# A change to a kernel

A Trainium2 kernel in Tile. Each change is traced through the code before it is run; then its result is given, and at the end why.

## The inputs

From the reference program:

~~~python
D_MODEL = 1024
BATCH = 1
SEQ = 512
DEPTH = 1
MIX_WIDTH = D_MODEL
DIFF_WIDTH = MIX_WIDTH // 2
GMLP_WIDTH = MIX_WIDTH - DIFF_WIDTH
DIFF_HEADS = 4
DIFF_HEAD_DIM = DIFF_WIDTH // (2 * DIFF_HEADS)
QK_WIDTH = DIFF_HEADS * DIFF_HEAD_DIM
GMLP_GROUPS = 8
GMLP_GROUP_DIM = GMLP_WIDTH // GMLP_GROUPS
CHUNK = 128
Q_BLOCK = 128
IN_WIDTH = 4 * QK_WIDTH + DIFF_WIDTH + 2 * GMLP_WIDTH
N_EXPERTS = 32
TOP_K = 4
D_FF = D_MODEL
SWIGLU_LIMIT = 7.0
SWIGLU_ALPHA = 1.702
EXPERT_BLOCK = 128
LN_EPS = 1e-5
DEEPNORM_ALPHA = (2.0 * DEPTH) ** 0.25
DEEPNORM_BETA = (8.0 * DEPTH) ** -0.25
kernel_name = "hybrid_diffattn_gmlp_moe_deepnorm"
_first_inputs = setup_inputs
_narrow_inputs = setup_inputs
~~~

The reference program's inputs, by name, type and shape:

~~~text
x: float32 [1, 512, 1024]
w_in: float32 [1, 1024, 2560]
lambda_q1: float32 [1, 64]
lambda_k1: float32 [1, 64]
lambda_q2: float32 [1, 64]
lambda_k2: float32 [1, 64]
subln_g: float32 [1, 128]
gmlp_ln_g: float32 [1, 512]
gmlp_ln_b: float32 [1, 512]
w_spatial: float32 [1, 8, 128, 128]
b_spatial: float32 [1, 8, 128]
w_o: float32 [1, 1024, 1024]
ln1_g: float32 [1, 1024]
ln1_b: float32 [1, 1024]
w_router: float32 [1, 1024, 32]
b_router: float32 [1, 32]
w_up: float32 [1, 32, 1024, 2048]
b_up: float32 [1, 32, 2048]
w_down: float32 [1, 32, 1024, 1024]
b_down: float32 [1, 32, 1024]
ln2_g: float32 [1, 1024]
ln2_b: float32 [1, 1024]
~~~

## The kernel

This version passes the check below. Parts that the changes do not touch are left out, as marked.

~~~python
import math
from contextlib import ExitStack
import concourse.bass as bass
from concourse import mybir
from concourse._compat import with_exitstack
from concourse.masks import make_identity
F32 = mybir.dt.float32
# ... lines 8 to 13 stand in the diff
PSUM = bass.MemoryType.PSUM
S = 512
D = 1024
NT = 4
KT = 8
NE = 32
ALPHA = 2.0 ** 0.25
EPS = 1e-5
# ... lines 22 to 27 left out
RAW_BUFS = 6
RING_N = 5
# ... lines 30 to 32 left out
RSQRT_SEED = float(0x5F3759DF - (1 << 22) + (1 << 30))
# ... lines 34 to 44 left out
        for _ in range(max(2, (len(stacked) + len(mid)) // k // 2)):
# ... lines 46 to 49 left out
def moe_layer(ctx, tc, x, w_in, lambda_q1, lambda_k1, lambda_q2, lambda_k2, subln_g, gmlp_ln_g,
# ... lines 51 to 54 left out
    psp = ctx.enter_context(tc.tile_pool(name="ps", bufs=1, space=PSUM))
    PG = psp.tile([128, 1024], F32, name="PG")
    PL = psp.tile([128, 1024], F32, name="PL")
    PD = psp.tile([128, 1024], F32, name="PD")
    X0 = psp.tile([128, 512], F32, name="X0")
    X1 = psp.tile([128, 512], F32, name="X1")
    xb = [X0, X1]
    count = {}
    def nxt(kind, n):
        count[kind] = count.get(kind, -1) + 1
        return count[kind] % n
    def xbank():
# ... lines 67 to 74 stand in the diff
            n *= v
        a = t[0:p, off:off + n]
        if len(shape) == 2:
            a = a.rearrange("p (a b) -> p a b", a=shape[0])
# ... lines 79 to 85 stand in the diff
    small = [0]
    def sm(*shape, p=128, dt=F32):
        n = 1
        for v in shape:
            n *= v
        o = small[0]
        small[0] += n
        assert small[0] <= SMALL_WORDS, small
        a = view(SM, o, *shape, p=p)
        return a if dt is F32 else a.bitcast(dt)
# ... lines 96 to 121 stand in the diff
    def load_part(g, j, parts):
        if g not in wraw:
            wraw[g] = view(raw_tile(), 0, 8, 512)
        n = 8 // parts
        nc.sync.dma_start(wraw[g][:, j * n:(j + 1) * n], win_v[:, j * n:(j + 1) * n, COL[g]:COL[g] + 512])
    def load_group(g, parts=2):
        for j in range(parts):
            load_part(g, j, parts)
    nc.sync.dma_start(xs[:, 0], x2[0:128])
    load_part("v", 0, 4)
    for i in range(1, NT):
# ... lines 133 to 140 stand in the diff
    ones = view(t_const, 128, 128)
    nc.gpsimd.memset(ones, 1.0)
    maskneg = view(t_const, 0, 128)
# ... lines 144 to 149 stand in the diff
    tri_str = view(t_const, 384, 128)
    nc.gpsimd.affine_select(out=tri_str, in_=ones, pattern=[[1, 128]], base=0,
                            channel_multiplier=-1, compare_op=OP.is_gt, fill=0.0)
    iota = words("iota", 128)
# ... lines 154 to 156 left out
    pcol = sm(1)
    nc.gpsimd.iota(pcol, pattern=[[0, 1]], base=0, channel_multiplier=1,
                   allow_small_or_imprecise_dtypes=True)
    xTh = view(BC, 0, 8, 512)
    xTl = view(BC, 4096, 8, 512)
    xs_v = xs.rearrange("p i (q k) -> p i q k", k=8)
    half_banks = [PD[:, 0:512], PD[:, 512:1024], X0, X1]
    for i in range(NT):
        ts_ = slice(i * 128, (i + 1) * 128)
        for hf in range(2):
            pt = half_banks[(2 * i + hf) % 4].rearrange("p (k t) -> p k t", k=4)
            for k in range(4):
# ... lines 169 to 186 stand in the diff
            for i in range(NT):
                ts_ = slice(i * 128, (i + 1) * 128)
                for kk in range(2):
                    kt = 2 * j + kk
                    nc.tensor.matmul(banks[i], xTh[:, kt, ts_], wh[:, kk], start=(kt == 0), stop=False)
                    nc.tensor.matmul(banks[i], xTh[:, kt, ts_], wl[:, kk], start=False, stop=False)
# ... lines 193 to 227 stand in the diff
    nc.vector.tensor_tensor(lprod[:, 1], lamv[:, 2], lamv[:, 3], op=OP.mult)
    nc.vector.tensor_reduce(lsum, lprod, axis=AX.X, op=OP.add)
    nc.scalar.activation(lsum, lsum, AF.Exp)
    nc.vector.scalar_tensor_tensor(nlam, lsum[:, 1:2], LAMBDA_INIT, lsum[:, 0:1],
# ... lines 232 to 377 stand in the diff
        if s == 0:
            return slice(FIXED_EXPERT, FIXED_EXPERT + 1)
        return bass.ds(nc.sync.value_load(eid[0:1, s:s + 1], min_val=0, max_val=NE - 1), 1)
    wu_l = w_up[0].rearrange("e (p k) f -> e p k f", p=128)
# ... lines 382 to 384 left out
    def load_up(e, part, heavy):
        raw = raw_tile()
        if heavy:
            dst = raw.rearrange("p (k g f) -> p k g f", k=8, g=2)
            for g in range(2):
                nc.sync.dma_start(dst[:, :, g], wu_h[e, :, :, g, part].rearrange("o p k f -> (o p) k f"))
        else:
            dst = raw.rearrange("p (k f) -> p k f", k=2)
            nc.sync.dma_start(dst, wu_l[e, :, part * 2:part * 2 + 2].rearrange("o p k f -> (o p) k f"))
        return raw
    def load_down(e, part, heavy):
        raw = raw_tile()
        if heavy:
            src = wd_h[e, :, :, part]
            dst = raw.rearrange("p (k f) -> p k f", k=8)
        else:
            src = wd_l[e, :, part * 4:part * 4 + 4]
# ... lines 402 to 409 stand in the diff
    st1 = sm(2, 6)
    mv1 = sm(2)
    nv1, rs1, t1 = sm(1), sm(1), sm(1)
    lg = view(t_r, 384, 2, 32)
    mx8 = sm(4, 8)
    ix8 = view(t_r, 448, 4, 8).bitcast(U32)
    nmx = sm(4)
    gs4 = sm(4)
    g4 = view(t_r, 480, 4, 4)
    idf = view(t_r, 496, 4, 4)
    t_k2 = words("k2", 1024)
# ... lines 421 to 424 left out
    G = view(t_r, 256, 4, 32)
    xrs = []
    for i in range(2):
        xrs.append(view(W, i * 1024, 1024))
# ... lines 429 to 444 stand in the diff
            nc.vector.bn_stats(st_[:, c], tv[:, c])
        nc.vector.bn_aggr(mv_, st_)
        nc.vector.tensor_scalar(nv_, mv_[:, 1:2], EPS, -0.5, op0=OP.add, op1=OP.mult)
        rsqrt(rs_, nv_, t_)
        nc.vector.scalar_tensor_tensor(t, t, mv_[:, 0:1], g, op0=OP.subtract, op1=OP.mult)
        nc.vector.scalar_tensor_tensor(t, t, rs_, b, op0=OP.mult, op1=OP.add)
    x1v = x1.rearrange("p i (q k) -> p i q k", k=8)
    def ln1_route(i, P):
        xr = xrs[i % 2]
        if i >= 2:
            nc.sync.dma_start(xr, x2[i * 128:(i + 1) * 128])
# ... lines 456 to 462 stand in the diff
                nc.tensor.transpose(tp[:, k], x1v[:, i, :, hf * 4 + k], ident)
            (nc.scalar.copy if hf == 0 else nc.vector.tensor_copy)(x1T[:, hf * 4:hf * 4 + 4], tp)
        lp = xbank()[:, 0:32]
        for k in range(KT):
            nc.tensor.matmul(lp, x1T[:, k], wr[:, k], start=(k == 0), stop=(k == 7))
        lgi = lg[:, i % 2]
        nc.vector.tensor_tensor(lgi, lp, brb, op=OP.add)
# ... lines 470 to 500 left out
    nc.vector.tensor_tensor(bmask[:, 0:3], bge[:, 0:3], bge[:, 1:4], op=OP.subtract)
    nc.vector.tensor_copy(bmask[:, 3:4], bge[:, 3:4])
    nc.vector.tensor_reduce(ecol, bge[:, 1:4], axis=AX.X, op=OP.add)
    nc.vector.scalar_tensor_tensor(ecol, ecol, -32.0, pcol, op0=OP.mult, op1=OP.add)
    for (dst, src) in ((ccol, ecol), (crow, e32)):
        nc.vector.tensor_scalar(dst, src, float(FIXED_EXPERT), 1e6, op0=OP.is_equal, op1=OP.mult)
        nc.vector.tensor_tensor(dst, dst, src, op=OP.subtract)
    cj = sm(1)
    ncj = sm(1)
    nc.vector.tensor_scalar_add(cj, pcol, float(S))
# ... lines 511 to 517 stand in the diff
        prev = P
    ln1_route(NT - 1, prev)
    for part in range(2, 4):
        raw_of[(0, "u", part)] = load_up(slot_expert(0), part, False)
    t_rt = raw_tile()
    rtn = [0]
    def rt(*shape, p=128):
        n = 1
        for v in shape:
# ... lines 527 to 534 left out
        rows = slice(b * 32, (b + 1) * 32)
# ... lines 536 to 543 left out
    def list_cols(lp, rows, dst=None):
# ... lines 545 to 590 left out
    nc.vector.tensor_reduce(rank, cmp_, axis=AX.X, op=OP.add)
# ... lines 592 to 617 left out
    tb = tokc.unsqueeze(2).to_broadcast([128, 4, 32])
# ... lines 619 to 622 left out
    nc.vector.scalar_tensor_tensor(R[:, :, :, 3], gsv, 1.0 / SWIGLU, R[:, :, :, 2].bitcast(F32),
                                   op0=OP.mult, op1=OP.subtract)
    onehot = words("p64", 32, F32R)
    nc.vector.tensor_copy(onehot, P4)
    heavy = [r for r in range(1, NE) if capacity(r) > 128]
    onehot_h = words("p64h", 2 * len(heavy), F32R).rearrange("p (g s) -> p g s", g=2)
# ... lines 629 to 635 stand in the diff
    nc.vector.tensor_scalar_add(braw[64:128], braw[64:128], 1.0)
    bup = words("bup", 1024, F32R)
    nc.scalar.copy(bup, braw)
    for b in (1, 3):
        rows = slice(b * 32, (b + 1) * 32)
        nc.vector.tensor_tensor(bup[rows], braw[rows], bup[rows].bitcast(F32), op=OP.subtract)
    oh = view(words("oh", 512, F32R), 0, 4, 128)
    t_xy = words("k2", 1024)
    ys.append(t_xy)
    def list_mask(s, blk, rows):
        for i in range(NT):
# ... lines 647 to 653 left out
    def transpose_half(dst, src, hf, rows):
        sv = src.rearrange("p (q k) -> p q k", k=8)
        tp = xbank()[:, 0:4 * rows].rearrange("p (k t) -> p k t", k=4)
# ... lines 657 to 673 left out
    class Slot:
        def __init__(self, s):
            self.s = s
            self.nblk = (capacity(s) + 127) // 128
            self.rows = capacity(s) // self.nblk
            self.stacked = self.rows <= 64
            self.down_psum = PD
            assert not self.stacked or self.rows == 64
            self.lists, self.xg, self.xT, self.aT, self.y = [], [], [], [], []
        def mask(self, b):
            list_mask(self.s, b, self.rows)
        def fetch(self, b):
            idx, gt, _ = list_rows(self.s, self.rows)
# ... lines 687 to 692 left out
        def t_a(self, b, hf):
            if hf == 0:
                self.aT.append(t_buf(self.rows))
            transpose_half(self.aT[b], act2[b][0:self.rows], hf, self.rows)
        def bias(self, P, gl, c0, start=True):
            ks = slice(gl * 64, gl * 64 + 64)
            nc.tensor.matmul(P, onehot[ks, self.s:self.s + 1].to_broadcast([64, self.rows]), bup[ks, c0:c0 + 512],
                             start=start, stop=False)
        def bias_h(self, P, gl, q):
            v = onehot_h[:, gl, self.s - heavy[0]:self.s - heavy[0] + 1].to_broadcast([128, self.rows])
            nc.tensor.matmul(P[:, gl * 256:gl * 256 + 256], v, bup[:, q * 256:q * 256 + 256], start=False, stop=False)
        def stacked_mm(self, P, T, k, hi, lo, first, last):
            both = T[:, k]
            for c in range(2):
# ... lines 707 to 721 stand in the diff
            def mm(*hl):
                for n, P in enumerate(Ps):
                    for c in range(2):
                        cs = slice(c * 512, (c + 1) * 512)
                        nc.tensor.matmul(P[0:64, cs], low_ident[64:128], hl[n][64:128, cs], start=False, stop=True)
            return copies, mm
        def act(self, q):
            if self.nblk == 1:
                r_ = slice(0, self.rows)
                return act2[0][r_], PG[r_], PL[r_]
            P = (PG, PL)[q % 2].rearrange("p (b n) -> p b n", b=2)
# ... lines 733 to 740 left out
        def out_a(self, hf):
# ... lines 742 to 744 left out
            else:
                if hf == 0:
                    self.y = [y_buf(), y_buf()]
                P = (PD, PL)[hf].rearrange("p (b n) -> p b n", b=2)
                for b in range(2):
                    nc.scalar.activation(self.y[b][:, hf * 512:hf * 512 + 512], P[:, b], AF.Copy,
                                         scale=self.lists[b][1])
# ... lines 752 to 754 left out
        def up_chunks(self):
            out_ = []
            if self.stacked:
                for kt in range(KT):
                    for gl in range(2):
                        def mm(hi, lo, kt=kt, gl=gl):
                            P = (PG, PL)[gl]
# ... lines 762 to 765 left out
                        def src(t, kt=kt, gl=gl):
# ... lines 767 to 769 left out
            elif self.nblk == 1:
                for kt in range(KT):
                    for gl in range(2):
                        P = (PG, PL)[gl][0:self.rows]
# ... lines 774 to 867 left out
    for hf in range(2):
# ... lines 869 to 872 left out
        P = (PD, PG, PL, PD)[i]
# ... lines 874 to 893 left out
    for (_, c0), (r1, c1) in zip(CAP_STEPS, CAP_STEPS[1:]):
# ... lines 895 to 899 left out
    nc.vector.tensor_reduce(nbc, gts, axis=AX.X, op=OP.add)
# ... lines 901 to 932 left out
    L = RING_N
# ... lines 934 to 936 left out
    def at(c, f, lead=L):
# ... lines 938 to 946 left out
        last = {}
# ... lines 948 to 963 left out
    for n, sl in enumerate(slots):
        nb = sl.nblk
        c0 = where[(n - 2, "u", 8 if nb == 1 else 2)] if n >= 2 else 0
# ... lines 967 to 987 left out
        for hf in range(nb):
# ... lines 989 to 994 left out
    def emit_splits(c, upto):
        while emitted[0] < min(upto, len(stream)):
            key, (part, src, shape, _), last = stream[emitted[0]]
            if key is None:
                if part > c:
                    return
                ready[emitted[0]] = src()
            else:
                ready[emitted[0]] = split_ring(src(raw_of[key + (part,)]), *shape)
            emitted[0] += 1
            if last:
# ... lines 1006 to 1011 stand in the diff
            emit_splits(c, c + 1)
            stream[c][1][3](*ready.pop(c))
            emit_splits(c + 1, limit(c + 1))
            for _, f in events.pop(c, []):
                f()
        for c in sorted(events):
            for _, f in events[c]:
                f()
    itm = sm(9)
# ... lines 1021 to 1029 left out
    with tc.For_i(0, trips, 1) as it:
# ... lines 1031 to 1053 left out
        def transposed(dst, src):
            sv = src.rearrange("p (q k) -> p q k", k=8)
            for hf in range(2):
                tp = xb[hf].rearrange("p (k t) -> p k t", k=4)
# ... lines 1058 to 1061 left out
        for c in range(4):
            P = (PG, PL)[c // 2][:, (c % 2) * 512:(c % 2) * 512 + 512]
# ... lines 1064 to 1070 left out
        nc.scalar.activation(sg, g, AF.Sigmoid, scale=SWIGLU)
# ... lines 1072 to 1080 left out
        nc.scalar.activation(y, PD, AF.Copy, scale=gt)
# ... lines 1082 to 1096 left out
def kernel(**inputs):
# ... lines 1098 to 1104 left out
    for name in _INS:
        a = _np.ascontiguousarray(inputs[name])
        arrays[f"in_{name}_dram"] = a
        args.append(nc.dram_tensor(f"in_{name}_dram", a.shape, _mybir.dt.from_np(a.dtype), kind="ExternalInput").ap())
    for i, (shape, dtype) in enumerate(_OUTS):
        dt = _mybir.dt.from_np(_np.dtype(dtype))
        args.append(nc.dram_tensor(f"out_{i}_dram", shape, dt, kind="ExternalOutput").ap())
# ... lines 1112 to 1116 left out
~~~

## The check

Each version is built for the chip and then run in the instruction-level simulator with its race detector on. The run must end, and the outputs must be finite and agree with the reference within bounds. A version can fail by a data race, a semaphore race, a deadlock, NaN or inf, wrong values, a read of memory that it has not written, or a refusal by the build. The simulator fills memory that was never written with NaN and refuses most reads of bytes that still belong to an earlier tile. Tile gives a tile its slot at its first write; tiles of one tag take their slots in the order in which the code first writes them, while other ready work may be reordered; a deadlock over slots is found when the kernel is built.

## Change 1, to the kernel above

~~~diff
--- before.py
+++ after.py
@@ -8,6 +8,7 @@
 F32R = mybir.dt.float32r
 I32 = mybir.dt.int32
 U32 = mybir.dt.uint32
+BF16 = mybir.dt.bfloat16
 AF = mybir.ActivationFunctionType
 OP = mybir.AluOpType
 AX = mybir.AxisListType
@@ -67,8 +68,9 @@
         return xb[nxt("x", 2)]
     def words(tag, n, dt=F32, bufs=1):
         return pool.tile([128, n], dt, tag=tag, bufs=bufs, name=f"{tag}_{nxt('tile', 1 << 30)}")
-    def raw_tile(dt=F32):
-        return words("raw", 4096, dt, bufs=RAW_BUFS)
+    def raw_tile(dt=F32, at=None):
+        j = nxt("raw", RAW_BUFS) if at is None else at
+        return words(f"raw{j}", 4096, dt)
     def view(t, off, *shape, p=128):
         n = 1
         for v in shape:
@@ -79,7 +81,7 @@
         elif len(shape) == 3:
             a = a.rearrange("p (a b c) -> p a b c", a=shape[0], b=shape[1])
         return a
-    ring = words("ring", RING_N * 2048, F32R)
+    ring = [words(f"ring{j}", 2048, F32R) for j in range(RING_N)]
     BC = words("bc", 8192, F32R)
     W = words("w", 6144)
     SM = words("small", SMALL_WORDS)
@@ -96,26 +98,36 @@
     def split_to(hi, lo, src, eng=nc.vector):
         nc.scalar.copy(hi, src)
         eng.tensor_tensor(lo, src, hi.bitcast(F32), op=OP.subtract)
+    ring_n = [3]
+    def ring_next():
+        return ring[nxt("ring", ring_n[0])]
+    def ring_new(j, dt=F32R):
+        ring[j] = words(f"ring{j}", 2048, dt)
+        return ring[j]
     def split_ring(src, *shape, eng=nc.vector):
-        o = nxt("ring", RING_N) * 2048
-        hi = view(ring, o, *shape)
-        lo = view(ring, o + 1024, *shape)
+        e = ring_next()
+        hi = view(e, 0, *shape)
+        lo = view(e, 1024, *shape)
         split_to(hi, lo, src, eng)
         return hi, lo
-    def rsqrt(y, nvh, t):
+    def rsqrt_steps(y, nvh, t):
         one = nvh.shape[-1] == 1
-        nc.vector.tensor_single_scalar(t.bitcast(I32), nvh.bitcast(I32), 1, op=OP.logical_shift_right)
-        nc.vector.tensor_scalar(y.bitcast(I32), t.bitcast(I32), -1.0, RSQRT_SEED, op0=OP.mult, op1=OP.add)
+        steps = [lambda: nc.vector.tensor_single_scalar(t.bitcast(I32), nvh.bitcast(I32), 1, op=OP.logical_shift_right),
+                 lambda: nc.vector.tensor_scalar(y.bitcast(I32), t.bitcast(I32), -1.0, RSQRT_SEED, op0=OP.mult,
+                                                 op1=OP.add)]
         for _ in range(3):
             if one:
-                nc.vector.scalar_tensor_tensor(t, y, nvh, y, op0=OP.mult, op1=OP.mult)
+                steps.append(lambda: nc.vector.scalar_tensor_tensor(t, y, nvh, y, op0=OP.mult, op1=OP.mult))
             else:
-                nc.vector.tensor_tensor(t, y, y, op=OP.mult)
-                nc.vector.tensor_tensor(t, t, nvh, op=OP.mult)
-            nc.vector.scalar_tensor_tensor(y, t, 1.5, y, op0=OP.add, op1=OP.mult)
+                steps.append(lambda: nc.vector.tensor_tensor(t, y, y, op=OP.mult))
+                steps.append(lambda: nc.vector.tensor_tensor(t, t, nvh, op=OP.mult))
+            steps.append(lambda: nc.vector.scalar_tensor_tensor(y, t, 1.5, y, op0=OP.add, op1=OP.mult))
+        return steps
+    def rsqrt(y, nvh, t):
+        for f in rsqrt_steps(y, nvh, t):
+            f()
     x2 = x[0]
     xs = view(raw_tile(), 0, 4, 1024)
-    t_hh = raw_tile()
     win_v = w_in[0].rearrange("(p k) f -> p k f", p=128)
     COL = {"q": 0, "k": 512, "v": 1024, "gu": 1536, "gv": 2048}
     wraw = {}
@@ -133,8 +145,27 @@
         nc.sync.dma_start(xs[:, i], x2[i * 128:(i + 1) * 128])
     for j in range(1, 4):
         load_part("v", j, 4)
+    load_group("gv")
+    gln = view(words("k2", 1024), 0, 2, 512)
+    nc.sync.dma_start(gln[:, 0], gmlp_ln_g.partition_broadcast(128))
+    nc.sync.dma_start(gln[:, 1], gmlp_ln_b.partition_broadcast(128))
+    t_lam = words("bup", 1024)
+    lamv = view(t_lam, 0, 4, 64)
+    for n, v in enumerate((lambda_q1, lambda_k1, lambda_q2, lambda_k2)):
+        nc.sync.dma_start(lamv[:, n], v.partition_broadcast(128))
+    gcol = sm(1)
+    nc.sync.dma_start(gcol, subln_g.rearrange("o e -> e o"))
+    bsp = sm(8)
+    nc.sync.dma_start(bsp, b_spatial[0].rearrange("g t -> t g"))
+    wsraw = view(W, 2048, 8, 128)
+    nc.sync.dma_start(wsraw, w_spatial[0].rearrange("g t s -> t g s"))
     load_group("q")
     load_group("k")
+    t_r = words("r", 512)
+    wr = view(t_r, 0, 8, 32)
+    nc.sync.dma_start(wr, w_router[0].rearrange("(p k) e -> p k e", p=128))
+    brb = sm(32)
+    nc.sync.dma_start(brb, b_router.partition_broadcast(128))
     ident = words("ident", 128)
     make_identity(nc, ident)
     t_const = words("oh", 512)
@@ -144,6 +175,10 @@
     nc.gpsimd.memset(maskneg, 0.0)
     nc.gpsimd.affine_select(out=maskneg, in_=maskneg, pattern=[[-1, 128]], base=0,
                             channel_multiplier=1, compare_op=OP.is_ge, fill=-1e30)
+    ident_b = words("lowid", 128, BF16)
+    nc.gpsimd.tensor_copy(ident_b, ident)
+    mask_b = words("zeros", 128, BF16)
+    nc.gpsimd.tensor_copy(mask_b, maskneg)
     tri_inc = view(t_const, 256, 128)
     nc.gpsimd.affine_select(out=tri_inc, in_=ones, pattern=[[1, 128]], base=0,
                             channel_multiplier=-1, compare_op=OP.is_ge, fill=0.0)
@@ -169,18 +204,16 @@
                 nc.tensor.transpose(pt[:, k], xs_v[:, i, :, hf * 4 + k], ident)
             ks = slice(hf * 4, hf * 4 + 4)
             split_to(xTh[:, ks, ts_], xTl[:, ks, ts_], pt)
-    def proj_T(g, banks):
-        for j in range(4):
-            wh, wl = split_ring(wraw[g][:, 2 * j:2 * j + 2], 2, 512)
-            for kk in range(2):
-                kt = 2 * j + kk
-                for c in range(4):
-                    cs = slice(c * 128, (c + 1) * 128)
-                    nc.tensor.matmul(banks[c], wh[:, kk, cs], xTh[:, kt], start=(kt == 0), stop=False)
-                    nc.tensor.matmul(banks[c], wh[:, kk, cs], xTl[:, kt], start=False, stop=False)
-                for c in range(4):
-                    cs = slice(c * 128, (c + 1) * 128)
-                    nc.tensor.matmul(banks[c], wl[:, kk, cs], xTh[:, kt], start=False, stop=(kt == 7))
+    def proj_T(g, c0, banks, j):
+        wv = wraw[g].rearrange("p k (c h f) -> p k h c f", c=2, h=2)
+        wh, wl = split_ring(wv[:, 2 * j:2 * j + 2, c0], 2, 2, 128)
+        for kk in range(2):
+            kt = 2 * j + kk
+            for c in range(2):
+                nc.tensor.matmul(banks[c], wh[:, kk, c], xTh[:, kt], start=(kt == 0), stop=False)
+                nc.tensor.matmul(banks[c], wh[:, kk, c], xTl[:, kt], start=False, stop=False)
+            for c in range(2):
+                nc.tensor.matmul(banks[c], wl[:, kk, c], xTh[:, kt], start=False, stop=(kt == 7))
     def proj_N(g, banks):
         for j in range(4):
             wh, wl = split_ring(wraw[g][:, 2 * j:2 * j + 2], 2, 512)
@@ -193,35 +226,11 @@
                     nc.tensor.matmul(banks[i], xTl[:, kt, ts_], wh[:, kk], start=False, stop=(kt == 7))
     gl_banks = [PG[:, 0:512], PG[:, 512:1024], PL[:, 0:512], PL[:, 512:1024]]
     proj_N("v", gl_banks)
-    t_v = raw_tile(F32R)
+    t_v = raw_tile(F32R, 5)
     vh, vl = view(t_v, 0, 4, 512), view(t_v, 2048, 4, 512)
     for i in range(NT):
         split_to(vh[:, i], vl[:, i], gl_banks[i])
-    proj_T("q", half_banks)
-    t_q = raw_tile(F32R)
-    qTh, qTl = view(t_q, 0, 4, 512), view(t_q, 2048, 4, 512)
-    for c in range(4):
-        split_to(qTh[:, c], qTl[:, c], half_banks[c])
-    lamv = view(t_hh, 0, 4, 64)
-    for n, v in enumerate((lambda_q1, lambda_k1, lambda_q2, lambda_k2)):
-        nc.sync.dma_start(lamv[:, n], v.partition_broadcast(128))
-    wsraw = view(t_hh, 256, 8, 128)
-    nc.sync.dma_start(wsraw, w_spatial[0].rearrange("g t s -> t g s"))
-    gcol = sm(1)
-    nc.sync.dma_start(gcol, subln_g.rearrange("o e -> e o"))
-    bsp = sm(8)
-    nc.sync.dma_start(bsp, b_spatial[0].rearrange("g t -> t g"))
-    t_r = words("r", 512)
-    wr = view(t_r, 0, 8, 32)
-    nc.sync.dma_start(wr, w_router[0].rearrange("(p k) e -> p k e", p=128))
-    brb = sm(32)
-    nc.sync.dma_start(brb, b_router.partition_broadcast(128))
-    proj_T("k", gl_banks)
-    t_k = raw_tile(F32R)
-    kTh, kTl = view(t_k, 0, 4, 512), view(t_k, 2048, 4, 512)
-    for c in range(4):
-        split_to(kTh[:, c], kTl[:, c], gl_banks[c])
-    lprod = view(t_hh, 2304, 2, 64)
+    lprod = view(t_lam, 256, 2, 64)
     lsum = sm(2)
     nlam = sm(1)
     nc.vector.tensor_tensor(lprod[:, 0], lamv[:, 0], lamv[:, 1], op=OP.mult)
@@ -232,146 +241,326 @@
                                    op0=OP.subtract, op1=OP.subtract)
     gcol8 = sm(1)
     nc.vector.tensor_scalar_mul(gcol8, gcol, 1.0 - LAMBDA_INIT)
-    t_ws = raw_tile(F32R)
-    wsTh = view(t_ws, 0, 8, 128)
-    wsTl = view(t_ws, 1024, 8, 128)
-    wsm = view(t_hh, 1280, 8, 128)
+    proj_N("gv", half_banks)
+    wsTh = view(ring[3], 0, 8, 128)
+    wsTl = view(ring[3], 1024, 8, 128)
+    wsm = view(W, 3072, 8, 128)
     for half in range(2):
-        pt = xbank().rearrange("p (g t) -> p g t", g=4)
+        pt = (PL[:, 0:512], PL[:, 512:1024])[half].rearrange("p (g t) -> p g t", g=4)
         for g in range(4):
             nc.tensor.transpose(pt[:, g], wsraw[:, half * 4 + g], ident)
         nc.vector.tensor_tensor(wsm[:, half * 4:half * 4 + 4], pt,
                                 tri_inc.unsqueeze(1).to_broadcast([128, 4, 128]), op=OP.mult)
     split_to(wsTh, wsTl, wsm)
-    t_a = raw_tile(F32R)
-    aTh, aTl = view(t_a, 0, 4, 512), view(t_a, 2048, 4, 512)
-    load_group("gv")
-    load_group("gu")
-    oT = view(W, 4096, 4, 512)
-    mx = sm(4, 2)
-    ssum = sm(4, 2)
-    rs = sm(4, 2)
-    def scores(h):
-        for i in range(NT):
-            n = (i + 1) * 128
-            rows = slice((h % 2) * 64, (h % 2) * 64 + 64)
-            sc = PD.rearrange("p (b n) -> p b n", b=2)
-            qs = slice(i * 128, (i + 1) * 128)
-            for b in range(2):
-                c = 2 * b + h // 2
-                nc.tensor.matmul(sc[:, b, 0:n], qTh[rows, c, qs], kTh[rows, c, 0:n], start=True, stop=False)
-                nc.tensor.matmul(sc[:, b, 0:n], qTh[rows, c, qs], kTl[rows, c, 0:n], start=False, stop=False)
-                nc.tensor.matmul(sc[:, b, 0:n], qTl[rows, c, qs], kTh[rows, c, 0:n], start=False, stop=True)
-            nc.vector.tensor_tensor(sc[:, :, n - 128:n], sc[:, :, n - 128:n],
-                                    maskneg.unsqueeze(1).to_broadcast([128, 2, 128]), op=OP.add)
-            u = nxt("softmax", 4)
-            nc.vector.tensor_reduce(mx[:, u], sc[:, :, 0:n], axis=AX.X, op=OP.max)
-            nc.vector.tensor_scalar_mul(mx[:, u], mx[:, u], -0.125)
-            p = view(W, (u % 2) * 1024, 2, 512)
-            for b in range(2):
-                nc.scalar.activation(p[:, b, 0:n], sc[:, b, 0:n], AF.Exp, bias=mx[:, u, b:b + 1],
-                                     scale=0.125, accum_out=ssum[:, u, b:b + 1])
-            nc.vector.reciprocal(rs[:, u], ssum[:, u])
-            nc.vector.tensor_tensor(rs[:, u, 1:2], rs[:, u, 1:2], nlam, op=OP.mult)
-            nc.vector.tensor_scalar_mul(p[:, 0, 0:n], p[:, 0, 0:n], rs[:, u, 0:1])
-            nc.vector.scalar_tensor_tensor(p[:, 0, 0:n], p[:, 1, 0:n], rs[:, u, 1:2], p[:, 0, 0:n],
-                                           op0=OP.mult, op1=OP.add)
-            tp = xbank().rearrange("p (j t) -> p j t", j=4)
-            for j in range(i + 1):
-                nc.tensor.transpose(tp[:, j], p[:, 0, j * 128:(j + 1) * 128], ident)
-            split_to(aTh[:, 0:i + 1, qs], aTl[:, 0:i + 1, qs], tp[:, 0:i + 1])
-    def av(h):
-        o = xbank()
-        es = slice(h * 128, (h + 1) * 128)
-        for j in range(NT):
-            q = slice(j * 128, 512)
-            nc.tensor.matmul(o[:, q], vh[:, j, es], aTh[:, j, q], start=(j == 0), stop=False)
-            nc.tensor.matmul(o[:, q], vh[:, j, es], aTl[:, j, q], start=False, stop=False)
-            nc.tensor.matmul(o[:, q], vl[:, j, es], aTh[:, j, q], start=False, stop=(j == 3))
-        nc.scalar.copy(oT[:, h], o)
-    for h in range(4):
-        scores(h)
-        av(h)
-    zero = words("k2", 1024)
+    gvb = view(W, 2048, 4, 512)
+    t_vn = raw_tile(F32R, 0)
+    vnh, vnl = view(t_vn, 0, 4, 512), view(t_vn, 2048, 4, 512)
+    st = sm(4, 6)
+    mv = sm(4, 2)
+    nv4, rstd, t4 = sm(4), sm(4), sm(4)
+    for i in range(NT):
+        nc.scalar.activation(gvb[:, i], half_banks[i], AF.Gelu)
+        nc.vector.bn_stats(st[:, i], gvb[:, i])
+        nc.vector.bn_aggr(mv[:, i], st[:, i])
+    nc.vector.tensor_scalar(nv4, mv[:, :, 1], EPS, -0.5, op0=OP.add, op1=OP.mult)
+    rsqrt(rstd, nv4, t4)
+    for i in range(NT):
+        nc.vector.scalar_tensor_tensor(gvb[:, i], gvb[:, i], mv[:, i, 0:1], gln[:, 0], op0=OP.subtract, op1=OP.mult)
+        nc.vector.scalar_tensor_tensor(gvb[:, i], gvb[:, i], rstd[:, i:i + 1], gln[:, 1], op0=OP.mult, op1=OP.add)
+        split_to(vnh[:, i], vnl[:, i], gvb[:, i])
+    t_q = raw_tile(F32R, 1)
+    t_k = raw_tile(F32R, 2)
+    qTh, qTl = view(t_q, 0, 4, 512), view(t_q, 2048, 4, 512)
+    kTh, kTl = view(t_k, 0, 4, 512), view(t_k, 2048, 4, 512)
+    def proj_qk(g, c0, P, parts=range(4)):
+        th, tl = (qTh, qTl) if g == "q" else (kTh, kTl)
+        banks = [P[:, 0:512], P[:, 512:1024]]
+        for j in parts:
+            proj_T(g, c0, banks, j)
+            if j == 3:
+                for n in range(2):
+                    split_to(th[:, c0 + 2 * n], tl[:, c0 + 2 * n], banks[n])
+    proj_qk("q", 0, PG)
+    zb = gvb
+    for gg in range(2):
+        zt = [PL[:, 0:256], X0[:, 0:256], PL[:, 512:768], X1[:, 0:256]]
+        for g4 in range(4):
+            g = gg * 4 + g4
+            gs = slice(g * 64, (g + 1) * 64)
+            nc.tensor.matmul(zt[g4], wsTh[:, g], vnh[:, :, gs], start=True, stop=False)
+            nc.tensor.matmul(zt[g4], wsTh[:, g], vnl[:, :, gs], start=False, stop=False)
+            nc.tensor.matmul(zt[g4], wsTl[:, g], vnh[:, :, gs], start=False, stop=True)
+            nc.scalar.activation(zb[:, :, gs], zt[g4].rearrange("p (c d) -> p c d", c=4),
+                                 AF.Identity, bias=bsp[:, g:g + 1])
+    zero = words("bup", 1024)
     nc.gpsimd.memset(zero, 0.0)
     x1d = tc.dram_tile([S + 128, D], F32, name="x1d")
     accd = tc.dram_tile([S + 128, D], F32, name="accd")
     nc.sync.dma_start(x1d[S:S + 128], zero)
     nc.sync.dma_start(accd[S:S + 128], zero)
-    gln = view(words("bup", 1024), 0, 2, 512)
-    nc.sync.dma_start(gln[:, 0], gmlp_ln_g.partition_broadcast(128))
-    nc.sync.dma_start(gln[:, 1], gmlp_ln_b.partition_broadcast(128))
-    proj_N("gv", gl_banks)
-    gvb = view(W, 2048, 4, 512)
-    t_vn = raw_tile(F32R)
-    vnh, vnl = view(t_vn, 0, 4, 512), view(t_vn, 2048, 4, 512)
-    st = sm(4, 6)
-    mv = sm(4, 2)
-    nv4, rstd, t4 = sm(4), sm(4), sm(4)
-    for i in range(NT):
-        nc.scalar.activation(gvb[:, i], gl_banks[i], AF.Gelu)
-        nc.vector.bn_stats(st[:, i], gvb[:, i])
-        nc.vector.bn_aggr(mv[:, i], st[:, i])
-    nc.vector.tensor_scalar(nv4, mv[:, :, 1], EPS, -0.5, op0=OP.add, op1=OP.mult)
-    rsqrt(rstd, nv4, t4)
-    for i in range(NT):
-        nc.vector.tensor_scalar(gvb[:, i], gvb[:, i], mv[:, i, 0:1], rstd[:, i:i + 1],
-                                op0=OP.subtract, op1=OP.mult)
-        nc.vector.tensor_tensor(gvb[:, i], gvb[:, i], gln[:, 0], op=OP.mult)
-        nc.gpsimd.tensor_tensor(gvb[:, i], gvb[:, i], gln[:, 1], op=OP.add)
-        split_to(vnh[:, i], vnl[:, i], gvb[:, i])
-    zb = gvb
-    for gg in range(2):
-        zt = PD.rearrange("p (g n) -> p g n", g=4)
-        for g4 in range(4):
-            g = gg * 4 + g4
-            gs = slice(g * 64, (g + 1) * 64)
-            nc.tensor.matmul(zt[:, g4], wsTh[:, g], vnh[:, :, gs], start=True, stop=False)
-            nc.tensor.matmul(zt[:, g4], wsTh[:, g], vnl[:, :, gs], start=False, stop=False)
-            nc.tensor.matmul(zt[:, g4], wsTl[:, g], vnh[:, :, gs], start=False, stop=True)
-            nc.scalar.activation(zb[:, :, gs], zt[:, g4].rearrange("p (c d) -> p c d", c=4),
-                                 AF.Identity, bias=bsp[:, g:g + 1])
-    proj_N("gu", gl_banks)
+    wraw["gu"] = view(raw_tile(at=0), 0, 8, 512)
+    load_group("gu")
+    wo_v = w_o[0].rearrange("(k p) f -> p k f", p=128)
+    woraw, woh, wol = [None, None], [None, None], [None, None]
+    def load_wo(hf, at):
+        woraw[hf] = view(raw_tile(at=at), 0, 4, 1024)
+        nc.sync.dma_start(woraw[hf], wo_v[:, hf * 4:hf * 4 + 4])
+    proj_qk("k", 0, PD)
+    oT = view(W, 4096, 4, 512)
+    mx = sm(4, 2)
+    ssum = sm(16, 2)
+    rs = sm(4, 1)
     mixh = view(BC, 0, 8, 512)
     mixl = view(BC, 4096, 8, 512)
-    sq = view(W, 0, 4, 512)
-    sel = sm(4, 4)
-    nc.gpsimd.memset(sel, 0.0)
-    for h in range(4):
-        nc.gpsimd.memset(sel[:, h, h:h + 1], 1.0)
-    for h in range(4):
-        nc.scalar.activation(sq[:, h], oT[:, h], AF.Square)
-    mp = xbank()
-    for h in range(4):
-        nc.tensor.matmul(mp[0:4], sel[:, h], sq[:, h], start=(h == 0), stop=(h == 3))
-    t_ub = raw_tile()
-    msv = view(t_ub, 2048, 3, 512, p=4)
-    nc.vector.tensor_scalar(msv[:, 0], mp[0:4], -0.5 / 128.0, -0.5 * EPS, op0=OP.mult, op1=OP.add)
-    rsqrt(msv[:, 1], msv[:, 0], msv[:, 2])
-    for h in range(4):
-        rp_ = xbank()
-        nc.tensor.matmul(rp_, ident[0:4, h:h + 1].to_broadcast([4, 128]), msv[:, 1], start=True, stop=True)
-        nc.vector.scalar_tensor_tensor(oT[:, h], oT[:, h], gcol8, rp_, op0=OP.mult, op1=OP.mult)
-        split_to(mixh[:, h], mixl[:, h], oT[:, h])
-    woraw = [view(raw_tile(), 0, 4, 1024) for _ in range(2)]
-    wo_v = w_o[0].rearrange("(k p) f -> p k f", p=128)
-    for hf in range(2):
-        nc.sync.dma_start(woraw[hf], wo_v[:, hf * 4:hf * 4 + 4])
-    ub = view(t_ub, 0, 4, 512)
-    for i in range(NT):
-        nc.scalar.activation(ub[:, i], gl_banks[i], AF.Gelu)
-        nc.vector.tensor_tensor(ub[:, i], ub[:, i], zb[:, i], op=OP.mult)
-        tp = xbank().rearrange("p (k t) -> p k t", k=4)
+    t_p = words("bup", 1024)
+    pbuf = [view(W, 0, 2, 512), view(W, 1024, 2, 512), view(t_p, 0, 2, 512)]
+    class Attend:
+        def __init__(self, u):
+            self.u, self.h, self.i = u, u // NT, u % NT
+            self.n = (self.i + 1) * 128
+            self.qs = slice(self.i * 128, self.n)
+            self.sc = (PG, PD)[u % 2].rearrange("p (b n) -> p b n", b=2)
+            self.p = pbuf[u % 3]
+            self.aT = view(ring[4], (u % 2) * 1024, 2, 4, 128)
+        def s_mm(self):
+            h, n, sc, qs = self.h, self.n, self.sc, self.qs
+            rows = slice((h % 2) * 64, (h % 2) * 64 + 64)
+            for b in range(2):
+                c = 2 * b + h // 2
+                nc.tensor.matmul(sc[:, b, 0:n], qTh[rows, c, qs], kTh[rows, c, 0:n], start=True, stop=False)
+                nc.tensor.matmul(sc[:, b, 0:n], qTh[rows, c, qs], kTl[rows, c, 0:n], start=False, stop=False)
+                nc.tensor.matmul(sc[:, b, 0:n], qTl[rows, c, qs], kTh[rows, c, 0:n], start=False, stop=False)
+                nc.tensor.matmul(sc[:, b, n - 128:n], ident_b, mask_b, start=False, stop=True)
+        def s_max(self):
+            u, n, sc = self.u, self.n, self.sc
+            nc.vector.tensor_reduce(mx[:, u % 4], sc[:, :, 0:n], axis=AX.X, op=OP.max)
+            nc.vector.tensor_scalar_mul(mx[:, u % 4], mx[:, u % 4], -0.125)
+        def s_exp(self):
+            u, n, sc, p = self.u, self.n, self.sc, self.p
+            for b in range(2):
+                nc.scalar.activation(p[:, b, 0:n], sc[:, b, 0:n], AF.Exp, bias=mx[:, u % 4, b:b + 1],
+                                     scale=0.125, accum_out=ssum[:, u, b:b + 1])
+        def s_mix(self):
+            u, n, p = self.u, self.n, self.p
+            r = rs[:, u % 4]
+            nc.vector.reciprocal(r, ssum[:, u, 1:2])
+            nc.vector.scalar_tensor_tensor(r, ssum[:, u, 0:1], nlam, r, op0=OP.mult, op1=OP.mult)
+            nc.vector.scalar_tensor_tensor(p[:, 0, 0:n], p[:, 1, 0:n], r, p[:, 0, 0:n], op0=OP.mult, op1=OP.add)
+        def t_mm(self):
+            self.tp = X0.rearrange("p (j t) -> p j t", j=4)[:, 0:self.i + 1]
+            for j in range(self.i + 1):
+                nc.tensor.transpose(self.tp[:, j], self.p[:, 0, j * 128:(j + 1) * 128], ident)
+        def t_split(self):
+            split_to(self.aT[:, 0, 0:self.i + 1], self.aT[:, 1, 0:self.i + 1], self.tp)
+        def v_mm(self):
+            h, i, aT, o = self.h, self.i, self.aT, X1[:, 0:128]
+            es = slice(h * 128, (h + 1) * 128)
+            for j in range(i + 1):
+                nc.tensor.matmul(o, vh[:, j, es], aT[:, 0, j], start=(j == 0), stop=False)
+                nc.tensor.matmul(o, vh[:, j, es], aT[:, 1, j], start=False, stop=False)
+                nc.tensor.matmul(o, vl[:, j, es], aT[:, 0, j], start=False, stop=(j == i))
+        def v_out(self):
+            nc.scalar.copy(oT[:, self.h, self.qs], X1[:, 0:128])
+    msv = sm(3, 4)
+    t_n = words("k2", 1024)
+    later = []
+    def split_later(hi, lo, src):
+        nc.scalar.copy(hi, src)
+        later.append(lambda: nc.vector.tensor_tensor(lo, src, hi.bitcast(F32), op=OP.subtract))
+    def flush():
+        while later:
+            later.pop(0)()
+    def rms_square(h):
+        nc.scalar.activation(view(t_n, 0, 512), oT[:, h], AF.Square)
+    drops = []
+    def drip(n):
+        for _ in range(min(n, len(drops))):
+            drops.pop(0)()
+    def rms_sums(h):
+        sq = view(t_n, 0, 512)
+        for i in range(NT):
+            nc.tensor.matmul(X1[:, 128 + i:129 + i], sq[:, i * 128:(i + 1) * 128], ones[:, 0:1], start=True, stop=True)
+        s0 = ssum[:, 4 * h:4 * h + 4, 0]
+        y, v, t = msv[:, 1], msv[:, 0], msv[:, 2]
+        nc.vector.scalar_tensor_tensor(y, s0, -0.5 * EPS, s0, op0=OP.mult, op1=OP.mult)
+        nc.vector.scalar_tensor_tensor(v, X1[:, 128:132], -0.5 / 128.0, y, op0=OP.mult, op1=OP.add)
+        drops.extend(rsqrt_steps(y, v, t))
+    def rms_rows(h):
+        for i in range(NT):
+            nc.tensor.matmul(X0[:, i * 128:(i + 1) * 128], msv[:, 1, i:i + 1].to_broadcast([128, 128]), ident,
+                             start=True, stop=True)
+        nc.vector.scalar_tensor_tensor(oT[:, h], oT[:, h], gcol8, X0, op0=OP.mult, op1=OP.mult)
+    def mix_attn(h, split=split_later):
+        split(mixh[:, h], mixl[:, h], oT[:, h])
+    gu_s = view(ring_new(3, F32), 0, 4, 512)
+    def gate(i):
+        nc.vector.tensor_tensor(gu_s[:, i], gu_s[:, i], zb[:, i], op=OP.mult)
+    def mix_gated(i):
+        tp = xb[i % 2].rearrange("p (k t) -> p k t", k=4)
         for k in range(4):
-            nc.tensor.transpose(tp[:, k], ub[:, i, k * 128:(k + 1) * 128], ident)
+            nc.tensor.transpose(tp[:, k], gu_s[:, i, k * 128:(k + 1) * 128], ident)
         ts_ = slice(i * 128, (i + 1) * 128)
         split_to(mixh[:, 4:8, ts_], mixl[:, 4:8, ts_], tp)
-    woh, wol = [], []
-    for hf in range(2):
-        woh.append(view(raw_tile(F32R), 0, 4, 1024))
-        wol.append(view(raw_tile(F32R), 0, 4, 1024))
-        for k in range(4):
-            split_to(woh[hf][:, k], wol[hf][:, k], woraw[hf][:, k])
+    def wo_part(i, kt, first, last):
+        P = (PL, PG, PD, PL)[i]
+        ts_ = slice(i * 128, (i + 1) * 128)
+        for n, (m, w) in enumerate(((mixh, woh), (mixh, wol), (mixl, woh))):
+            for c in range(2):
+                cs = slice(c * 512, (c + 1) * 512)
+                nc.tensor.matmul(P[:, cs], m[:, kt, ts_], w[kt // 4][:, kt % 4, cs],
+                                 start=(first and n == 0), stop=(last and n == 2))
+        return P
+    def alloc_wo(hf, jh, jl):
+        woh[hf], wol[hf] = (view(raw_tile(F32R, j), 0, 4, 1024) for j in (jh, jl))
+    def split_wo(hf, k, split=split_later):
+        split(woh[hf][:, k], wol[hf][:, k], woraw[hf][:, k])
+    att = [Attend(u) for u in range(16)]
+    qk = [("q", j) for j in range(4)] + [("k", j) for j in range(4)]
+    qkw = [None] * 8
+    def qk_split(f, split=split_later):
+        g, j = qk[f]
+        wv = wraw[g].rearrange("p k (c h f) -> p k h c f", c=2, h=2)
+        e = ring_next()
+        qkw[f] = view(e, 0, 2, 2, 128), view(e, 1024, 2, 2, 128)
+        split(*qkw[f], wv[:, 2 * j:2 * j + 2, 1])
+    def qk_mm(f, kk):
+        banks = [PL[:, 0:512], PL[:, 512:1024]]
+        wh, wl = qkw[f]
+        kt = 2 * qk[f][1] + kk
+        for c in range(2):
+            nc.tensor.matmul(banks[c], wh[:, kk, c], xTh[:, kt], start=(kt == 0), stop=False)
+            nc.tensor.matmul(banks[c], wh[:, kk, c], xTl[:, kt], start=False, stop=False)
+        for c in range(2):
+            nc.tensor.matmul(banks[c], wl[:, kk, c], xTh[:, kt], start=False, stop=(kt == 7))
+    def qk_out(g):
+        th, tl = (qTh, qTl) if g == "q" else (kTh, kTl)
+        for n in range(2):
+            split_later(th[:, 1 + 2 * n], tl[:, 1 + 2 * n], PL[:, 512 * n:512 * n + 512])
+        flush()
+    guw = {}
+    def gu_split(f, split=split_later):
+        j = f % 4
+        e = ring_next()
+        guw[f] = view(e, 0, 2, 512), view(e, 1024, 2, 512)
+        split(*guw[f], wraw["gu"][:, 2 * j:2 * j + 2])
+    def gu_mm(f, kk):
+        wh, wl = guw[f]
+        kt = 2 * (f % 4) + kk
+        for n in range(2):
+            i = 2 * (f // 4) + n
+            ts_ = slice(i * 128, (i + 1) * 128)
+            P = PL[:, n * 512:n * 512 + 512]
+            nc.tensor.matmul(P, xTh[:, kt, ts_], wh[:, kk], start=(kt == 0), stop=False)
+            nc.tensor.matmul(P, xTh[:, kt, ts_], wl[:, kk], start=False, stop=False)
+            nc.tensor.matmul(P, xTl[:, kt, ts_], wh[:, kk], start=False, stop=(kt == 7))
+    def gu_out(half):
+        nc.scalar.copy(gu_s[:, 2 * half:2 * half + 2], PL.rearrange("p (i f) -> p i f", i=2))
+    GU_SPLIT = [4, 5, 6, 7, 9, 10, 11, 12]
+    def fill(k):
+        f = k + 2
+        if f < 8:
+            if f < 6:
+                qk_split(f + 2)
+            qk_mm(f, 0)
+            qk_mm(f, 1)
+            if f % 4 == 3:
+                qk_out(qk[f][0])
+            if f == 4:
+                load_wo(0, 3)
+        if 6 <= k < 15:
+            g0, g1 = (max(0, 2 * k - 13), min(8, 2 * k - 11)) if k < 11 else (2 * k - 14, 2 * k - 12)
+            for g in range(g0, g1):
+                gu_mm(g // 2, g % 2)
+        if k in GU_SPLIT:
+            gu_split(GU_SPLIT.index(k))
+        if k in (10, 14):
+            gu_out((k - 10) // 4)
+        if k >= 5 and k % 4 == 1:
+            rms_sums(k // 4 - 1)
+        if k == 13:
+            alloc_wo(0, 4, 0)
+        if k in (13, 14, 15):
+            split_wo(0, k - 13)
+        if k >= 4 and k % 4 == 0:
+            rms_square(k // 4 - 1)
+        if k in (7, 11):
+            drip(99)
+            rms_rows(k // 4 - 1)
+        if k == 13:
+            load_wo(1, 1)
+        if k == 14:
+            mix_attn(0)
+            mix_attn(1)
+    with tc.manual_schedule():
+        qk_split(0)
+        qk_split(1)
+        flush()
+        for k in range(-2, 16):
+            late = k == 6
+            if k < 14 and not late:
+                att[k + 2].s_mm()
+                att[k + 2].s_max()
+            drip(2)
+            if k >= 0:
+                att[k].t_mm()
+                att[k].t_split()
+            drip(2)
+            if k >= 1:
+                att[k - 1].v_mm()
+                att[k - 1].v_out()
+            if k < 14 and not late:
+                att[k + 2].s_exp()
+            if -1 <= k < 15:
+                att[k + 1].s_mix()
+            flush()
+            drip(2)
+            if late:
+                att[k + 2].s_mm()
+                att[k + 2].s_max()
+                att[k + 2].s_exp()
+            fill(k)
+        for kt in range(2):
+            wo_part(0, kt, kt == 0, False)
+        drip(99)
+        att[15].v_mm()
+        att[15].v_out()
+        rms_rows(2)
+        rms_square(3)
+        for kt in range(2):
+            wo_part(1, kt, kt == 0, False)
+        mix_attn(2, split_to)
+        rms_sums(3)
+        drip(99)
+        for i in range(2):
+            nc.scalar.activation(gu_s[:, 2 * i:2 * i + 2], gu_s[:, 2 * i:2 * i + 2], AF.Gelu)
+        for kt in range(2):
+            wo_part(2, kt, kt == 0, False)
+        gate(0)
+        wo_part(0, 2, False, False)
+        rms_rows(3)
+        mix_attn(3, split_to)
+        split_wo(0, 3, split_to)
+        alloc_wo(1, 2, 3)
+        mix_gated(0)
+        wo_part(1, 2, False, False)
+        gate(1)
+        mix_gated(1)
+        split_wo(1, 0, split_to)
+        wo_part(2, 2, False, False)
+        wo_part(0, 3, False, False)
+        split_wo(1, 1, split_to)
+        gate(2)
+        mix_gated(2)
+        split_wo(1, 2, split_to)
+        wo_part(1, 3, False, False)
+        split_wo(1, 3, split_to)
+        gate(3)
+        mix_gated(3)
+        wo_part(2, 3, False, False)
+    def wo_rest(i):
+        for kt in range(4 if i < 3 else 0, KT):
+            P = wo_part(i, kt, kt == 0, kt == 7)
+        return P
     raw_of = {}
     eid = sm(32, p=1, dt=I32)
     def slot_expert(s):
@@ -402,8 +591,8 @@
             dst = raw.rearrange("p (k f) -> p k f", k=4)
         nc.sync.dma_start(dst, src.rearrange("o p k f -> (o p) k f"))
         return raw
-    t_b = raw_tile()
-    ln1 = view(t_b, 0, 2, 1024)
+    ln1 = view(ring_new(0, F32), 0, 2, 1024)
+    t_xT = ring_new(1, F32)
     nc.sync.dma_start(ln1[:, 0], ln1_g.partition_broadcast(128))
     nc.sync.dma_start(ln1[:, 1], ln1_b.partition_broadcast(128))
     x1 = view(W, 2048, 4, 1024)
@@ -429,16 +618,6 @@
         nc.sync.dma_start(xrs[i], x2[i * 128:(i + 1) * 128])
     for part in range(2):
         raw_of[(0, "u", part)] = load_up(slot_expert(0), part, False)
-    def wo_tile(i):
-        P = (PG, PL, PD, PG)[i]
-        ts_ = slice(i * 128, (i + 1) * 128)
-        for kt in range(KT):
-            for n, (m, w) in enumerate(((mixh, woh), (mixh, wol), (mixl, woh))):
-                for c in range(2):
-                    cs = slice(c * 512, (c + 1) * 512)
-                    nc.tensor.matmul(P[:, cs], m[:, kt, ts_], w[kt // 4][:, kt % 4, cs],
-                                     start=(kt == 0 and n == 0), stop=(kt == 7 and n == 2))
-        return P
     def layer_norm_rows(t, st_, mv_, nv_, rs_, t_, g, b):
         tv = t.rearrange("p (c n) -> p c n", c=2)
         for c in range(2):
@@ -456,7 +635,7 @@
         nc.vector.scalar_tensor_tensor(x1[:, i], xr, ALPHA, P, op0=OP.mult, op1=OP.add)
         layer_norm_rows(x1[:, i], st1, mv1, nv1, rs1, t1, ln1[:, 0], ln1[:, 1])
         nc.sync.dma_start(x1d[i * 128:(i + 1) * 128], x1[:, i])
-        x1T = view(t_b, 2048 + (i % 2) * 1024, 8, 128)
+        x1T = view(t_xT, (i % 2) * 1024, 8, 128)
         for hf in range(2):
             tp = xbank().rearrange("p (k t) -> p k t", k=4)
             for k in range(4):
@@ -511,7 +690,7 @@
     nc.vector.tensor_scalar_mul(ncj, cj, -1.0)
     prev = None
     for i in range(NT):
-        P = wo_tile(i)
+        P = wo_rest(i)
         if prev is not None:
             ln1_route(i - 1, prev)
             gates(i - 1)
@@ -629,7 +808,7 @@
     nc.vector.tensor_scalar(onehot_h[:, 1], P4[:, heavy[0]:heavy[-1] + 1], bge[:, 2:3], None, op0=OP.mult)
     nc.vector.tensor_tensor(onehot_h[:, 0], P4[:, heavy[0]:heavy[-1] + 1], onehot_h[:, 1].bitcast(F32),
                             op=OP.subtract)
-    zeros = words("zeros", 64, mybir.dt.bfloat16)
+    zeros = words("zeros", 128, BF16)
     nc.vector.memset(zeros, 0.0)
     low_ident = words("lowid", 64, F32R)
     nc.vector.tensor_copy(low_ident, ident[:, 64:128])
@@ -707,15 +886,14 @@
                 cs = slice(c * 512, (c + 1) * 512)
                 nc.tensor.matmul(P[:, cs], both, hi[:, cs], start=first, stop=False)
                 if last:
-                    nc.tensor.matmul(P[64:128, cs], zeros, zeros[:, 0:1].to_broadcast([128, 512]),
+                    nc.tensor.matmul(P[64:128, cs], zeros[:, 0:64], zeros[:, 0:1].to_broadcast([128, 512]),
                                      start=False, stop=True)
             for c in range(2):
                 cs = slice(c * 512, (c + 1) * 512)
                 nc.tensor.matmul(P[0:64, cs], both[:, 0:64], lo[:, cs], start=False, stop=False)
         def fold(self, Ps):
             def copies():
-                o = nxt("ring", RING_N) * 2048
-                hl = view(ring, o, 2, 1024)
+                hl = view(ring_next(), 0, 2, 1024)
                 for n, P in enumerate(Ps):
                     nc.scalar.copy(hl[64:128, n], P[64:128])
                 return hl[:, 0], hl[:, 1]
@@ -1006,6 +1184,10 @@
                 issue_load()
     def limit(c):
         return min([c + L] + [q + 1 + lead for q in range(c - 1, c + L) for lead, _ in events.get(q, [])])
+    ring_n[0] = RING_N
+    count["ring"] = -1
+    for j in (0, 1, 3):
+        ring_new(j)
     with tc.manual_schedule():
         emit_splits(0, limit(0))
         for c in range(len(stream)):
~~~

### Trace

1. Hunks in order.
- BF16 is added.
- `raw_tile` gets six one-slot tags, raw0 to raw5. The ring becomes five tiles.
- `ring_next`, `ring_new` and `rsqrt_steps` are new.
- Input loads are hoisted: gv, gln in tag k2, lambdas in bup, wsraw in W.
- `ident_b` takes tag lowid and `mask_b` takes tag zeros.
- `proj_T` now handles half the columns.
- t_v takes raw5. The gv path and `wsT` (ring3) come early; t_vn takes raw0, t_q raw1, t_k raw2.
- The attention loop becomes 16 `Attend` units over k = -2..15 under `manual_schedule`, with `later`, `drops` and `fill`.
- The w_o splits and products are interleaved with it.
- `ln1` goes to ring0 and x1T to ring1. `wo_tile` becomes `wo_rest`. `zeros` widens to 128. `fold` uses `ring_next`. Ring tiles 0, 1 and 3 are renewed before the expert stream.

2. Raw slots. Counted calls give xs 0, v 1, gv 2, q 3, k 4. t_vn at 0 follows the xs transposes, t_q at 1 follows `proj_N("v")`, and t_k at 2 follows `proj_N("gv")`. gu at 0 is loaded after the z matmuls that read `vnh` and `vnl`. Does `load_wo(0, 3)` overrun wraw q? It runs at k=2. The last q split, f=3, is emitted at k=-1 and its deferred half is flushed at k=0, so q is finished.

3. `load_wo(1, 1)` replaces t_q at k=13. The last reader of `qTh` is `att[15].s_mm()`, issued at k=13 ahead of `fill(13)`. The dependency is real and in the right direction.

4. Masking. `mask_b` adds -1e30 through `matmul(sc[:, b, n - 128:n], ident_b, mask_b, start=False, stop=True)`. Each b has its own bank (512 fp32), and the start matmul covers 0:n, so the bits are set where the mask adds. Accumulation is legal, and both operands are bf16 in SBUF.

5. PSUM in z. `zt` uses PL bank 0, X0, PL bank 1 and X1, so no two open groups share a bank. `rms_sums` writes X1 columns 128..131 with start=True. This clears bits but no data, and `v_out` has already been issued for X1[:, 0:128]. These are sound.

6. gu counts. k=6 gives g 0; k=7 gives 1,2; k=8 gives 3,4; k=9 gives 5,6; k=10 gives range(7, 8). Then k=11..14 give 8..15 in pairs. `gu_out(0)` follows g=7 and `gu_out(1)` follows g=15. `GU_SPLIT` index 7 is at k=12, before its use at k=14. The count is complete.

7. BC reuse. `mixh` and `mixl` lie on xTh/xTl. The first write is `mix_attn(0)` in `fill(14)`, after `gu_mm(7, 1)` in the same call. Program order gives the WAR edge.

8. rsqrt steps. With four columns, `rsqrt_steps` returns 2 + 3*3 = 11 steps, not the one-column 8. After `rms_sums(0)` at k=5, three `drip(2)` calls at k=6 cover six, two more calls at k=7 plus the third cover the rest, and `drip(99)` precedes `rms_rows(0)`. For h=2 and h=3, `drip(99)` also stands before the rows.

9. Deferred subtractions. `split_later` emits `nc.scalar.copy(hi, src)` at once and puts the lo write in `later`. Only `flush()` runs it. The calls are one before the loop, one per iteration, and one in `qk_out`. In an iteration the order is `s_mix`, `flush()`, `drip(2)`, the late block, `fill(k)`. Anything `fill(k)` defers is therefore written at iteration k+1.
- `fill(12)` defers the lo half of gu split 7; the flush at k=13 writes it before `fill(13)` lets raw0 change tile.
- `fill(13)` calls `split_wo(0, 0)`; the flush at k=14 writes `wol[0][:, 0]`.
- `fill(14)` calls `split_wo(0, 1)`, `mix_attn(0)` and `mix_attn(1)`; the flush at k=15 writes all three.
- `fill(15)` calls `split_wo(0, 2)`, which leaves the subtraction for `wol[0][:, 2]` in `later`. Who flushes it?

10. The lines after the loop, in order: `wo_part(0, kt...)` for kt 0 and 1, `drip(99)`, `att[15].v_mm()`, `v_out`, `rms_rows(2)`, `rms_square(3)`, `wo_part(1...)`, `mix_attn(2, split_to)`, `rms_sums(3)`, `drip(99)`, the Gelu pair, `wo_part(2...)`, `gate(0)`, `wo_part(0, 2, False, False)`. None calls `flush()`. `drip` pops `drops`, not `later`. `mix_attn(2, split_to)` writes its own halves directly and does not touch the list.

11. `wo_part(0, 2, ...)` loops over `(mixh, wol)` and reads `w[kt // 4][:, kt % 4, cs]`, which is `wol[0][:, 2]`, words 2048..3071 of the raw0 tile made by `alloc_wo(0, 4, 0)`. In that tile, parts 0 and 1 are written by flushes and part 3 by `split_wo(0, 3, split_to)`. Part 2 has no writer before the read. An unseen later flush could not help, since this matmul is already in the order. Those bytes still carry the gu weights of the earlier raw0 tile.

12. Remaining places. `load_up` part 0 takes raw5 (t_v, done). Part 1 takes raw0 and must outlast `wo_rest(3)`, which reads `wol[0]`. That matmul needs PL freed by `ln1_route(0)`, whose loads are issued ahead of this DMA, so no cycle shows. `alloc_wo(1, 2, 3)` follows the last s_mm (t_k) and `split_wo(0, 3)` (woraw[0]). `lowid` is 256 bytes in both uses. `ring_new(0)` and `ring_new(1)` follow the gu products.

13. Weighing: slots, banks and rotation hold in the printed lines. The missing flush after `fill(15)` is certain on every schedule, because the instruction is never emitted. The expected first failure is the refused read of `wol[0][:, 2]`, stale bytes of an earlier tile, at `wo_part(0, 2, ...)`.

Verdict before the run: it reads memory that it has not written, or goes out of bounds (chance of passing: 4 in 100).

### Result

The version read memory that it had not written, or went out of bounds.

~~~text
RuntimeError: Attempt to read data for sbuf tensor raw0_32_1302 (id: 38) accessed memory that's potentially conflicting with
  - raw0_26_553 (line 70, id: 32)
~~~

## Trying a fix

Steps 9 to 11 found it: `raw0_32_1302` is the `wol[0]` tile, and `raw0_26_553` the gu tile before it. A repair must emit the subtraction queued by `fill(15)` before `wo_part(0, 2, False, False)`. Every other `split_later` call is already flushed before its reader.

~~~diff
--- before.py
+++ after.py
@@ -520,4 +520,5 @@
                 att[k + 2].s_exp()
             fill(k)
+        flush()
         for kt in range(2):
             wo_part(0, kt, kt == 0, False)
~~~

The added `flush()` writes `wol[0][:, 2]` before its matmul and before `alloc_wo(1, 2, 3)` retires `woraw[0]`, so the subtraction reads live sources. It allocates no tile and touches no PSUM. The build had already completed, so slots are unlikely to deadlock. The remaining risk is a fault that the refused read hid: a race or wrong values in the later projection, or in the expert stream with its renewed ring tiles. Chance of passing: 86 in 100.

The patched version passed the check.

The check found no fault in the patched version. The patch cures the fault: it emits the missing write and changes no tile, bank or rotation. The change's interleaving stays whole. The call could also stand later, at any point ahead of `wo_part(0, 2, False, False)`, for instance after `drip(99)`. The patched version was not run on a chip.

## Why change 1 failed

The rule that decides the case is in the check as stated: the simulator refuses most reads of bytes that still belong to an earlier tile, this matmul's among them. Before the change, `split_to(woh[hf][:, k], wol[hf][:, k], woraw[hf][:, k])` wrote both halves in one call.

A chip would be harmed too: the code gave those words no new value, so the matmul would use old `gu` weights as the low part of `w_o` (not run).

The trace in hindsight. Steps 9 to 11 decided it.

One statement in step 9 is false: "Anything `fill(k)` defers is therefore written at iteration k+1". `qk_out` calls `flush()` itself, so in `fill(1)` and `fill(5)` the halves deferred up to that call are written inside it (in `fill(5)` the later `gu_split(1)` still waits for k=6), and what `fill(15)` defers has no next iteration. The verdict does not rest on it.

Recounted and right: the 11 rsqrt steps, the gu ranges, words 2048..3071. A deadlock over slots is found when the kernel is built, and the refused read came from the simulator after the build, so step 12's finding of no slot cycle held in the failing version. The pass of the patched version covers what the first run could not reach: the values that the later code computes stay within the check's bounds, which bears out the masking, banks, counts and reuse of bytes in steps 4 to 8 for that run.

To carry over. When a loop defers writes to a list and its body can add to the list after emptying it, list what the final trip leaves in the list and find a flush ahead of the first reader after the loop.
